# A change to a kernel

A Trainium2 kernel in raw Bass. Each change is traced through the code before it is run; then its result is given, and at the end why.

## The inputs

From the reference program:

~~~python
D_MODEL = 1024
BATCH = 1
SEQ = 128
DEPTH = 2
DEC_BATCH = 1
DEC_SEQ = 256
PAST_LEN = 128
GRID_W = 64
N_EVEN = (DEPTH + 1) // 2
N_ODD = DEPTH // 2
H_A = 4
DK_A = D_MODEL // 16
DV_A = D_MODEL // 8
GK_RANK = 16
GATE_TEMP = 16.0
H_B = 4
DK_B = D_MODEL // 16
DV_B = D_MODEL // 8
CHUNK = 64
REC_SIZES = (H_A * DK_A, H_A * DK_A, H_A * DV_A, H_A * DV_A, H_B * DK_B, H_B * DK_B, H_B * DV_B, H_B * DV_B, 2 * GK_RANK, 4 * H_B)
REC_IN = sum(REC_SIZES)
REC_OUT = H_A * DV_A + H_B * DV_B
HY_ORDER = 2
HY_EMB = 33
HY_BANDS = (HY_EMB - 1) // 2
HY_FFN = 64
HY_TARGET = 1e-2
HY_FAST_PCT = 0.3
HY_SLOW_PCT = 1.5
HY_MAX_DECAY = abs(math.log(HY_TARGET)) / HY_FAST_PCT
HY_MIN_DECAY = abs(math.log(HY_TARGET)) / HY_SLOW_PCT
N_GROUPS = 4
EXP_PER_GROUP = 4
N_EXPERTS = N_GROUPS * EXP_PER_GROUP
TOP_K = 2
D_EXPERT = D_MODEL // 2
N_MOD = 6
POS_THETA = 10000.0
EPS = 1e-6
kernel_name = 'hybrid_prefix_diffusion_gla_mlstm_hyena_hmoe'
~~~

The reference program's inputs, by name, type and shape:

~~~text
x_prompt: float32 [1, 128, 1024]
x_sample: float32 [1, 256, 1024]
state_gla: float32 [1, 1, 2, 4, 64, 128]
state_mlstm_c: float32 [1, 1, 2, 4, 64, 128]
state_mlstm_n: float32 [1, 1, 2, 4, 64]
state_mlstm_m: float32 [1, 1, 2, 4]
c: float32 [1, 1024]
c_ctx: float32 [1024]
norm1_w: float32 [2, 1024]
norm2_w: float32 [2, 1024]
norm_f_w: float32 [1024]
ada_w: float32 [2, 1024, 6144]
ada_b: float32 [2, 6144]
rec_w_in: float32 [1, 1024, 3120]
gla_gk_w: float32 [1, 2, 16, 256]
gla_gk_b: float32 [1, 2, 256]
mlstm_gate_b: float32 [1, 2, 2, 4]
gla_norm_w: float32 [1, 128]
mlstm_norm_w: float32 [1, 128]
rec_w_out: float32 [1, 1024, 1024]
hy_w_in: float32 [1, 1024, 3072]
hy_conv_w: float32 [1, 3, 3072]
hy_f_w1: float32 [1, 33, 64]
hy_f_b1: float32 [1, 64]
hy_f_freq1: float32 [1, 64]
hy_f_w2: float32 [1, 64, 64]
hy_f_b2: float32 [1, 64]
hy_f_freq2: float32 [1, 64]
hy_f_w3: float32 [1, 64, 4096]
hy_f_bias: float32 [1, 2, 1024]
hy_w_out: float32 [1, 1024, 1024]
moe_w_group: float32 [2, 1024, 4]
moe_b_group: float32 [2, 4]
moe_w_router: float32 [2, 1024, 16]
moe_b_router: float32 [2, 16]
moe_w_gate: float32 [2, 16, 1024, 512]
moe_w_up: float32 [2, 16, 1024, 512]
moe_w_down: float32 [2, 16, 512, 1024]
~~~

## The kernel

This version passes the check below. Parts that the changes do not touch are left out, as marked.

~~~python
import math
from contextlib import ExitStack
import numpy as np
import concourse.bass as bass
from concourse import mybir
F32 = mybir.dt.float32
U32 = mybir.dt.uint32
I32 = mybir.dt.int32
ALU = mybir.AluOpType
ACT = mybir.ActivationFunctionType
AX = mybir.AxisListType
P = 128
D = 1024
DC = D // P
LP, LS = 128, 256
T = LP + LS
NT = T // P
SEQS = [(0, LP), (LP, T)]
H = 4
DK, DV = 64, 128
RANK = 16
NMOD = 6
NG, EPG = 4, 4
NE = NG * EPG
CAP, STEP = 96, 32
NTILE = CAP // 32
FIXED = 3
# ... lines 28 to 41 stand in the diff
OVF = 3
XROWS = ROWS + OVF * NE * P
DE = D // 2
EPS = 1e-6
RING = 6
SLOT = 4096
NEG = -1.0e30
BIG = 1.0e4
V_CTX, V_C, V_N1, V_N2, V_NF, V_GKB, V_ADA, V_CONV = 0, 8, 16, 32, 48, 56, 60, 156
V_ALL = V_CONV + 72
def tables():
    i = np.arange(P)
    common = np.concatenate([
        np.eye(P), (i[:, None] < i[None, :]), np.tile(i, (P, 1)),
        i[:, None] + P * np.arange(NT)[None, :], np.tile([4, 3, 2, 1], (P, 1)),
        np.tile(ROWS - CAP + P * np.arange(NE), (P, 1))], axis=1).astype(np.float32)
    le, ge = i[:, None] <= i[None, :], i[:, None] >= i[None, :]
    zero = np.zeros((P, P))
# ... lines 60 to 72 left out
        return np.linspace(np.float32(a), np.float32(b), n, dtype=np.float32)
# ... lines 74 to 91 left out
def build(nc, A, O):
    ctx = ExitStack()
    with ctx:
# ... lines 95 to 97 left out
        def S(name):
            if name not in semaphores:
                semaphores[name] = ctx.enter_context(nc.semaphore(name))
            return semaphores[name]
        ring = sb("ring", [P, RING, SLOT])
# ... lines 103 to 105 left out
        ident, strict, iota = tc_[:, 0:P], tc_[:, P:2 * P], tc_[:, 2 * P:3 * P]
# ... lines 107 to 121 left out
        WORK = 19716
        work = sb("work", [P, WORK])
# ... lines 124 to 128 left out
        class Arena:
            def __init__(self):
                self.at, self.high = 0, 0
            def get(self, n, high=False, parts=P):
                if high:
                    a, self.high = self.high, self.high + n
                    assert self.high <= 2 * SLOT, self.high
                    return ring[0:parts, 4:6, :].rearrange("p a b -> p (a b)")[:, a:a + n]
                a, self.at = self.at, self.at + n
                assert self.at <= WORK, self.at
                return work[0:parts, a:a + n]
# ... lines 140 to 142 left out
        def claim(key, bank=None, keep=()):
# ... lines 144 to 153 left out
        def bank(key):
            return ps[jobs[key][0]]
# ... lines 156 to 159 left out
        def full(eng, key):
            b, use = jobs[key]
            eng.wait_ge(bank_full[b], use)
        def done(ins, key):
            ins.then_inc(bank_full[jobs[key][0]], 1)
        def free(ins, key):
            ins.then_inc(bank_free[jobs[key][0]], 1)
# ... lines 167 to 235 left out
        def claim_moe(l):
# ... lines 237 to 241 left out
            for p in range(NE):
# ... lines 243 to 248 left out
                for i in range(TILES[p]):
# ... lines 250 to 252 left out
                    claim((l, p, "Y", i), 4 + par)
# ... lines 254 to 303 left out
        def add_load(key, slot, src, last, wait=None):
# ... lines 305 to 359 left out
        adar = work[:, 18800:18800 + 512]
# ... lines 361 to 366 left out
        a.at = 0
# ... lines 368 to 411 left out
        a.at = 0
        stage = a.get(2 * NT * D)
        utok = a.get(NT * D).rearrange("p (j d) -> p j d", j=NT)
        ug = a.get(2 * D).rearrange("p (u d) -> p u d", u=2)
        a.at = 18436
# ... lines 417 to 426 left out
        rts = a.get(2 * P, parts=96)
        oh0 = a.get(NT * CAP).rearrange("p (j s) -> p j s", j=NT)
        a.at = 3840
        diag = a.get(2 * D).rearrange("p (v m n) -> p v m n", v=2, m=DC)
        a.at = 9216
        shift_bc = a.get(2 * D).rearrange("p (v d) -> p v d", v=2)
        a.at = 3072
        wrm = a.get(2 * DC * 32).rearrange("p (v k c) -> p v k c", v=2, k=DC)
        rkey, small, base, step_ = (a.get(NE) for _ in range(4))
        rank = a.get(RANKS)
        above = a.get(RANKS * RANKS).rearrange("p (e f) -> p e f", e=RANKS)
        assert a.at <= 3840
        extra = [uT.rearrange("p k t -> p (k t)")[:, k * D:(k + 1) * D] for k in range(3)] + [work[:, 11264:11264 + D]]
        shift_in = work[:, 2 * NT * D:3 * NT * D].rearrange("p (v d) -> p v d", v=3)
        b = Arena()
        xg = b.get(2 * DC * CAP).rearrange("p (u k s) -> p u k s", u=2, k=DC)
        sg = b.get(2 * P).rearrange("p (u n) -> p u n", u=2)
        hh = b.get(2 * P).rearrange("p (u n) -> p u n", u=2)
# ... lines 445 to 464 stand in the diff
        a = Arena()
        hsq = work[:, 2 * NT * D:3 * NT * D].rearrange("p (k t) -> p k t", k=DC)
        v_tok = a.get(NT * D).rearrange("p (j d) -> p j d", j=NT)
        x1_tok = a.get(NT * D).rearrange("p (j d) -> p j d", j=NT)
        x2T = a.get(DC * T).rearrange("p (k t) -> p k t", k=DC)
        hpm = a.get(6 * 512).rearrange("p (j s n) -> p j s n", j=NT, s=2)
        thy = a.get(14 * P)
        dcy = a.get(NT * D).rearrange("p (j n) -> p j n", j=NT)
        embT = a.get(T, parts=33)
        h1T = a.get(T, parts=64)
        h2T = a.get(T, parts=65)
        fprm = a.get(4, parts=64)
        hw1 = a.get(64, parts=33)
        hw2 = a.get(64, parts=64)
        assert a.at == 18436
        zall = a.get(2 * T)
        zc = zall.rearrange("p (u t) -> p u t", u=2)
        srt = zall[0:64, :].rearrange("p (u t) -> p u t", u=2)
# ... lines 483 to 493 left out
        def bc(ap, shape):
            return ap.to_broadcast(shape)
# ... lines 496 to 521 left out
        def _(sp):
            slot_last = [None] * RING
            def load(item):
# ... lines 525 to 527 left out
                elif isinstance(slot_last[slot], int):
                    p = NE - 2 + slot // 3
                    full(sp, (slot_last[slot], p, "GU", TILES[p] - 1))
# ... lines 531 to 538 left out
            def moe_loads(l):
# ... lines 540 to 543 left out
                def store(p):
                    u, n = p % 2, TILES[p]
                    for i in range(n):
                        evacuated(sp, (l, p, "Y", i))
                    dst = y_dram[BASES[p]:BASES[p] + CAPS[p], :].rearrange("(i t) (q n) -> q t i n", t=32, q=4)
                    for q in range(4):
                        sp.dma_start(dst[q], ysb[32 * q:32 * q + 32, u, 0:n, :]).then_inc(S(f"y{u}_stored"), 16)
                def expert_at(p):
                    if RANK_AT[p] is None:
                        return p
                    return sp.value_load(turns[0:1, RANK_AT[p]:RANK_AT[p] + 1], min_val=FIXED, max_val=NE - 1)
                def step(p):
                    u = p % 2
                    e = expert_at(p + 2)
                    ahead_by = 3 if p < AHEAD else 2
                    after = expert_at(p + ahead_by)
                    full(sp, (l, p, "GU", TILES[p] - 1))
                    if p == 0:
                        sp.wait_ge(S("rows1_loaded"), 16 * (l * (NE // 2) + 1))
                        sp.wait_ge(S("rows0_loaded"), 16 * (l * (NE // 2 - 1) + 1))
                    load_part(0, e, u)
                    load_part(1, e, u)
                    if p != AHEAD:
                        last_use = p + ahead_by - 3
                        full(sp, (l, last_use, "Y", TILES[last_use] - 1))
                        if last_use % 3 == 2:
# ... lines 570 to 576 stand in the diff
                    sp.dma_start(extra[3], src[:, 3, :]).then_inc(S("extra_loaded"), 16)
                if l == 0:
                    for slot in (0, 1, 4, 5, 2, 3):
                        if slot == 4:
                            full(sp, ("num", NT - 1, 1, 1))
                            full(sp, "shw")
                            sp.wait_ge(S("states_stored"), 16 * 14)
                        elif slot < 4 and slot_last[slot][0] == "ada_halves":
                            sp.wait_ge(S("ada_halves"), slot_last[slot][1])
                        elif slot < 4:
                            full(sp, slot_last[slot])
                        slot_last[slot] = None
                        load_part(slot % 3, slot // 3, slot // 3)
                    load_extra(2)
                else:
                    full(sp, ("inv", 3, 3))
                    for slot in (1, 3, 4, 5):
                        load_part(slot % 3, slot // 3, slot // 3)
                    for slot, m in ((2, 3), (0, DC - 1)):
                        full(sp, ("ho", m))
                        load_part(slot % 3, 0, 0)
                    load_extra(2)
                sp.wait_ge(S("turns_known"), l + 1)
                for p in range(NE - 2):
                    step(p)
                for slot in (0, 1, 3, 4):
                    slot_last[slot] = l
                for item in ahead[l]:
                    load(item)
# ... lines 606 to 612 stand in the diff
                    sp.wait_ge(S(f"token_rows_{j}"), 32 * (l + 1))
            def overflow_sp(l):
                sp.wait_ge(S("overflow_flag"), l + 1)
                over = sp.value_load(flag[0:1, 0:1], min_val=0, max_val=T + len(SMALLER) * STEP)
                with sp.If(over > CAP):
                    for p in PICKED:
                        evacuated(sp, (l, p, "Y", 0))
                    sp.nop().then_inc(S(f"over{l}_y_stored"), 16)
                    sp.wait_ge(S(f"over{l}_x_ready"), 1)
                    for c in range(OVF):
                        with sp.Fori(0, NE) as e:
                            n = e + NE * c
                            sp.wait_ge(S(f"over{l}_y_stored"), 16 * n + 16)
                            sp.dma_start(ug[:, 0, :], x_dram[ROWS:, :].rearrange("(e s) d -> e s d", s=P)[e + c * NE]).then_inc(S(f"over{l}_rows"), 16)
                            for kind in range(3):
                                k = 8 if kind < 2 else 4
                                sp.dma_start(ring[:, 1 + kind, :].rearrange("p (k n) -> p k n", k=k),
                                             moe_src(l, kind, e)).then_inc(S(f"over{l}_loaded"), 16)
                            sp.wait_ge(S(f"over{l}_y"), n + 1)
                            sp.dma_start(y_dram[ROWS:, :].rearrange("(e s) d -> e s d", s=P)[e + c * NE],
# ... lines 633 to 651 left out
        def _(pool):
# ... lines 653 to 696 left out
            for a0, p_, n in ((0, P, ROWS // P), (ROWS // P * P, ROWS % P, 1)):
                pool.dma_start(x_dram[a0:a0 + p_ * n, :].rearrange("(p a) (h n) -> p (a h) n", p=p_, n=512),
                               bc(zeros[0:p_].unsqueeze(1), [p_, 2 * n, 512])).then_inc(S("x_rows_cleared"), 16)
# ... lines 700 to 711 left out
            for l in range(2):
                for q in range(2):
                    pool.tensor_tensor(shw_in[:, :, 2 * l + q, :], wr[:, :, l, :],
                                       bc(ada[:, l, 3 * DC:4 * DC, q:q + 1], [P, DC, NG + NE]), ALU.mult).then_inc(S("shift_terms"), 1)
# ... lines 716 to 719 left out
            for d in range(2):
# ... lines 721 to 724 left out
                at = (LP - 1, 0)[d]
                pool.wait_ge(S("m_rows"), 1)
                pool.dma_start(O[5][0, 0, d].rearrange("(h o) -> h o", o=1), g36[32 * d:32 * d + 4, 2, at:at + 1]).then_inc(S("states_stored"), 16)
# ... lines 728 to 751 left out
                    pool.tensor_tensor(shift_bc[:, v, :].rearrange("p (k m r) -> p m r k", k=DC, m=DC),
                                       shift_in[:, v, :].rearrange("p (m r k) -> p m r k", m=DC, k=DC),
                                       shift_in[:, 2, :].rearrange("p (m r k) -> p m r k", m=DC, k=DC), ALU.add).then_inc(S("mod_rows_ready"), 1)
            def moe(l):
                pool.wait_ge(S("rows_known"), l + 1)
                if l == 0:
                    pool.wait_ge(S("x_rows_cleared"), 32)
                for n, j in enumerate(BY_ROWS):
                    pool.wait_ge(S("u_rows"), NT * l + n + 1)
                    for q in range(2):
                        pool.indirect_dma_start(x_dram, bass.IndirectOffsetOnAxis(ap=ridx[:, j, q:q + 1], axis=0),
                                                utok[:, j, :], None).then_inc(S("x_rows_stored"), 16)
                pool.wait_ge(S("x_rows_stored"), 16 * 2 * NT * (l + 1))
                for p in range(1, NE):
                    u, n = p % 2, CAPS[p]
                    if p >= 2:
                        full(pool, (l, p - 2, "X", 1))
                    pool.dma_start(ug[0:n, u, :], x_dram[BASES[p]:BASES[p] + n, :]).then_inc(S(f"rows{u}_loaded"), 16)
                def token_rows(written):
# ... lines 771 to 777 stand in the diff
                                                    bass.IndirectOffsetOnAxis(ap=(ridx, gidx)[l][:, j, q:q + 1], axis=0)).then_inc(S(f"token_rows_{j}"), 16)
                pool.wait_ge(S("overflow_flag"), l + 1)
                over = pool.value_load(flag[0:1, 0:1], min_val=0, max_val=T + len(SMALLER) * STEP)
                with pool.If(over > CAP):
                    for n in range(2 * NE * OVF):
                        pool.dma_start(x_dram[ROWS + 64 * n:ROWS + 64 * n + 64, :].rearrange("p (h n) -> p h n", h=2),
                                       bc(zeros[0:64].unsqueeze(1), [64, 2, 512])).then_inc(S(f"over{l}_cleared"), 16)
                    pool.wait_ge(S(f"over{l}_cleared"), 16 * 2 * NE * OVF)
                    for j in range(NT):
                        for q in range(2):
                            pool.indirect_dma_start(x_dram, bass.IndirectOffsetOnAxis(ap=ridx[:, j, q:q + 1], axis=0),
                                                    utok[:, j, :], None).then_inc(S(f"over{l}_scattered"), 16)
                    pool.wait_ge(S(f"over{l}_scattered"), 16 * 2 * NT)
                    pool.nop().then_inc(S(f"over{l}_x_ready"), 1)
                    pool.wait_ge(S(f"over{l}_y_stored"), 16 * NE * OVF + 16)
                    token_rows(y_dram)
                with pool.Else():
                    token_rows(y_dram[0:ROWS, :])
# ... lines 796 to 819 left out
        def _(act):
# ... lines 821 to 838 left out
            def ada_rows(l, pair):
# ... lines 840 to 845 left out
                free(act.copy(adar, bank(("adam", l, pair))[:]), ("adam", l, pair))
# ... lines 847 to 854 left out
            for j in range(NT):
                full(act, ("x", j, 0))
                free(act.copy(xT[:, 0:4, j * P:(j + 1) * P], bank(("x", j, 0))[:].rearrange("p (n t) -> p n t", n=4)), ("x", j, 0))
# ... lines 858 to 905 left out
            for k in range(4):
                full(act, ("keT", k))
                free(act.copy(ke_s[:, 2 * k:2 * k + 2, :], bank(("keT", k))[:, 0:2 * P].rearrange("p (a n) -> p a n", a=2)), ("keT", k))
# ... lines 909 to 919 left out
            act.copy(atok, bank("mtok")[:, 0:108].rearrange("p (j c) -> p j c", j=NT)).then_inc(S("atok"), 1)
# ... lines 921 to 924 left out
            free(act.copy(kbt, bank("kbt")[:, 0:2 * P].rearrange("p (a n) -> p a n", a=2)), "kbt")
# ... lines 926 to 934 left out
            for d in range(2):
                full(act, ("C", d))
                free(act.copy(Cout[:, d, :], bank(("C", d))[:, 0:258]), ("C", d))
            ada_rows(1, 0)
            def mixed(j, hf):
                full(act, ("mixT", j, hf))
                free(act.copy(uT[:, 4 * hf:4 * hf + 4, j * P:(j + 1) * P], bank(("mixT", j, hf))[:].rearrange("p (n t) -> p n t", n=4)), ("mixT", j, hf))
# ... lines 942 to 965 left out
            def spectrum(st, qs=range(6)):
                for q in qs:
                    full(act, ("K", st, q))
                    free(act.copy(Kf[st % 2][:, q, :], bank(("K", st, q))[:]), ("K", st, q))
# ... lines 970 to 972 left out
            def moe(l):
# ... lines 974 to 984 left out
                act.wait_ge(S("mod_rows_ready"), 2 * (l + 1))
                act.wait_ge(S("token_rstd"), l + 1)
                for j in range(NT):
                    for hf in range(2):
                        key = ("xt", l, j, hf)
                        full(act, key)
                        dst = utok[:, j, :].rearrange("p (k m r) -> p m r k", k=DC, m=DC)[:, 4 * hf:4 * hf + 4]
                        free(act.activation(dst, bank(key)[:].rearrange("p (m r k) -> p m r k", m=4, k=DC), ACT.Copy,
                                            scale=R1[6][:, j:j + 1]), key)
                act.wait_ge(S("exp_in"), l + 1)
                act.activation(R5[1], R5[0], ACT.Exp).then_inc(S("exp_out"), 1)
                def rows_in(p):
                    full(act, (l, p, "X", 0))
                    free(act.copy(xg[:, p % 2, 0:4, 0:CAPS[p]],
                                  bank((l, p, "X", 0))[:, 0:4 * CAP].rearrange("p (k s) -> p k s", k=4)[:, :, 0:CAPS[p]]), (l, p, "X", 0))
                def silu(p, i):
                    full(act, (l, p, "GU", i))
# ... lines 1002 to 1010 stand in the diff
                              bank((l, 0, "X", 1))[:, 0:4 * CAP].rearrange("p (k s) -> p k s", k=4)[:, :, 0:CAPS[0]]), (l, 0, "X", 1))
                for i in range(TILES[0]):
                    silu(0, i)
                for i in range(TILES[0] - 1):
                    rows_out(0, i)
                rows_in(1)
                for p in range(1, NE):
                    for i in range(TILES[p]):
                        silu(p, i)
                        if i:
                            rows_out(p, i - 1)
                        else:
                            rows_out(p - 1, TILES[p - 1] - 1)
                        if i == 0 and p < NE - 1:
                            rows_in(p + 1)
                        if i == min(1, TILES[p] - 1) and l == 1 and p in KEEP_AT:
                            n = KEEP_AT.index(p)
                            full(act, ("xk", n))
                            free(act.copy(x_tok[:, n // 2, n % 2 * 512:(n % 2 + 1) * 512], bank(("xk", n))[:]), ("xk", n))
                        if i == min(1, TILES[p] - 1) and l == 1 and p in PICK_AT:
                            n = PICK_AT.index(p)
                            full(act, ("pick", n))
                            free(act.copy(pick[:, n, :, :], bank(("pick", n))[:, 0:len(PICKED) * P].rearrange("p (i t) -> p i t", i=len(PICKED))), ("pick", n))
                rows_out(NE - 1, TILES[NE - 1] - 1)
                act.wait_ge(S("overflow_flag"), l + 1)
                over = act.value_load(flag[0:1, 0:1], min_val=0, max_val=T + len(SMALLER) * STEP)
                with act.If(over > CAP):
                    with act.Fori(0, NE * OVF) as n:
                        act.wait_ge(S(f"over{l}_x"), n + 1)
                        act.copy(xov[:, 0:4, :], ps[0][:].rearrange("p (k s) -> p k s", k=4)).then_inc(S(f"over{l}_xcopy"), 1)
# ... lines 1041 to 1043 left out
                        act.copy(yov[:, 0:512], ps[5][:]).then_inc(S(f"over{l}_ya"), 1)
# ... lines 1045 to 1075 left out
            for m in range(3 * DC):
# ... lines 1077 to 1080 left out
                if 1 <= m <= 2 * DC:
# ... lines 1082 to 1084 left out
                    free(act.copy(dst, bank(("zt", q))[:, 0:T].rearrange("p (j n) -> p j n", j=NT)), ("zt", q))
            for st in range(4):
                for r in range(2):
                    full(act, ("F", st, r))
                    free(act.copy(Fo[:, r, :], bank(("F", st, r))[:]), ("F", st, r))
# ... lines 1090 to 1099 left out
        def _(v):
# ... lines 1101 to 1115 left out
            def ada_cols(l, pair):
                key = ("adac", l, pair)
                at = V_ADA + l * NMOD * DC + 2 * DC * pair
                full(v, key)
                rows = bank(key)[:].rearrange("p (m q r) -> p m q r", m=4, q=4)[:, :, :, 0:2]
                bias = vecT[:, at:at + 2 * DC].rearrange("p (q m) -> p m q", m=4).unsqueeze(3)
                out = ada[:, l, 2 * DC * pair:2 * DC * (pair + 1), :].rearrange("p (q m) v -> p m q v", m=4)
                free(v.tensor_tensor(out, rows, bc(bias, [P, 4, 4, 2]), ALU.add), key)
            def gains(name):
# ... lines 1125 to 1129 left out
                v.scalar_tensor_tensor(mA[:], ada[:, l, (part + 1) * DC:(part + 2) * DC, :], 1.0,
                                       bc(vecT[:, NVEC[name]:NVEC[name] + DC].unsqueeze(2), [P, DC, 2]),
# ... lines 1132 to 1188 left out
            for m in range(4):
                for a0, a1 in SEQS:
# ... lines 1191 to 1193 left out
                    ins = v.tensor_tensor_scan(dst, bc(ones[:, 0:1], [P, a1 - a0]), src, 0.0, ALU.mult, ALU.add)
# ... lines 1195 to 1204 left out
            v.tensor_tensor(gt.rearrange("p m (j t) -> p (m j) t", j=NT), gt.rearrange("p m (j t) -> p (m j) t", j=NT),
                            bc(refs.rearrange("p m j -> p (m j)").unsqueeze(2), [P, 4 * NT, P]),
# ... lines 1207 to 1216 left out
            def scans(src, dst, op, init):
                for d in range(2):
                    for q, (a0, a1) in enumerate(SEQS):
# ... lines 1220 to 1223 left out
                        ins = v.tensor_tensor_scan(d_, bc(ones[r, 0:1], [4, a1 - a0]), s_, init(r, q), ALU.mult, op)
# ... lines 1225 to 1243 left out
            for d in range(2):
                for j in range(NT):
                    full(v, ("A", d, j))
                    free(v.copy_predicated(A_sb[:, d, j, :].rearrange("p (h t) -> p h t", h=H), bc(amask[d].unsqueeze(1), [P, H, P]),
# ... lines 1248 to 1345 left out
            def route_weights(l):
# ... lines 1347 to 1349 left out
                chain(v.scalar_tensor_tensor(mA[:], ada[:, l, 4 * DC:5 * DC, :], 1.0,
                                             bc(vecT[:, NVEC[f"moe{l}"]:NVEC[f"moe{l}"] + DC].unsqueeze(2), [P, DC, 2]),
                                             ALU.add, ALU.mult))
                chain(v.memset(wrm, 0.0))
                for q in range(2):
                    v.tensor_tensor(wrm[:, q, :, 0:NG + NE], wr[:, :, l, :], bc(mA[:, :, q:q + 1], [P, DC, NG + NE]), ALU.mult)
                for q in range(2):
                    ins = v.tensor_tensor(diag[:, q, :, :], bc(ident.unsqueeze(1), [P, DC, P]), bc(mA[:, :, q:q + 1], [P, DC, P]), ALU.mult)
# ... lines 1358 to 1363 left out
            for l in range(2):
                for j in range(NT):
                    at = (2 * l + min(j, 1)) * 20
                    ins = v.tensor_tensor(route_c[:, l, j, :], bank("shw")[:, at:at + 20], b20[:, l, :], ALU.add)
# ... lines 1368 to 1395 left out
            def first_of(out, vals, tmp, top):
                chain(v.tensor_reduce(top, vals, AX.X, ALU.max))
                chain(v.tensor_tensor(tmp, vals, bc(top.unsqueeze(2), [P, NT, 4]), ALU.is_equal))
                chain(v.tensor_tensor(tmp, tmp, bc(w4.unsqueeze(1), [P, NT, 4]), ALU.mult))
                chain(v.tensor_reduce(R1[9], tmp, AX.X, ALU.max))
                chain(v.tensor_tensor(out, tmp, bc(R1[9].unsqueeze(2), [P, NT, 4]), ALU.is_equal))
# ... lines 1402 to 1422 left out
            def moe(l):
# ... lines 1424 to 1432 left out
                free(v.tensor_tensor(lg, logits, bc(R1[6].unsqueeze(2), [P, NT, NG + NE]), ALU.mult), ("rtt", l))
# ... lines 1434 to 1437 left out
                o1, o2, t16, rows = R16
# ... lines 1439 to 1442 left out
                for p in range(1, FIXED):
                    v.memset(base[:, p:p + 1], float(BASES[p]))
                gl = lg[:, :, 0:NG]
                first_of(goh, gl, tmp, gmax)
                chain(v.tensor_tensor(R5[0][:, :, 0:4], gl, bc(gmax.unsqueeze(2), [P, NT, 4]), ALU.subtract))
                el = lg[:, :, NG:].rearrange("p j (g e) -> p j g e", g=NG)
                t44 = t16.rearrange("p j (g e) -> p j g e", g=NG)
                chain(v.tensor_tensor(t44, el, bc(goh.unsqueeze(3), [P, NT, NG, EPG]), ALU.mult))
# ... lines 1451 to 1454 left out
                v.tensor_tensor(R5[0][:, :, 4:5], m2.unsqueeze(2), m1.unsqueeze(2), ALU.subtract).then_inc(S("exp_in"), 1)
                g4 = goh.unsqueeze(3)
                for oh, dst in ((oh1, o1), (oh2, o2)):
                    chain(v.tensor_tensor(dst.rearrange("p j (g e) -> p j g e", g=NG), bc(g4, [P, NT, NG, EPG]),
                                          bc(oh.unsqueeze(2), [P, NT, NG, EPG]), ALU.mult))
# ... lines 1460 to 1470 left out
                for j in range(NT):
                    ins = v.tensor_scalar(oh0[:, j, :], iota[:, 0:CAP], pl[:, j, 0:1], mask[:, j, 0:1], ALU.is_equal, ALU.mult)
# ... lines 1473 to 1476 left out
                chain(v.scalar_tensor_tensor(rkey, cnt, float(NE), iota[:, 0:NE], ALU.mult, ALU.subtract))
                of, than = rkey[:, FIXED:].unsqueeze(1), rkey[:, FIXED:].unsqueeze(2)
                chain(v.tensor_tensor(above, bc(of, [P, RANKS, RANKS]), bc(than, [P, RANKS, RANKS]), ALU.is_gt))
                chain(v.tensor_reduce(rank, above, AX.X, ALU.add))
                late = above[:, 0, :]
                v.tensor_scalar(small[:, FIXED:], rank, float(SMALLER[0]), float(STEP), ALU.is_ge, ALU.mult)
                v.tensor_scalar(above[:, 1, :], rank, float(SMALLER[1]), float(STEP), ALU.is_ge, ALU.mult)
                v.tensor_scalar(above[:, 2, :], rank, -float(SMALLER[1]), 0.0, ALU.add, ALU.max)
                v.tensor_scalar(base[:, FIXED:], rank, float(CAP), float(FIXED * CAP), ALU.mult, ALU.add)
                chain(v.tensor_scalar(late, rank, -float(SMALLER[0]), 0.0, ALU.add, ALU.max))
                v.tensor_tensor(small[:, FIXED:], small[:, FIXED:], above[:, 1, :], ALU.add)
                chain(v.tensor_tensor(late, late, above[:, 2, :], ALU.add))
                chain(v.scalar_tensor_tensor(base[:, FIXED:], late, -float(STEP), base[:, FIXED:], ALU.mult, ALU.add))
                chain(v.tensor_tensor(step_, small, base, ALU.subtract))
                chain(v.tensor_tensor(step_, step_, obase, ALU.add))
                chain(v.tensor_tensor(rows, pl, bc(base.unsqueeze(1), [P, NT, NE]), ALU.add))
                chain(v.tensor_tensor(pl, pl, bc(small.unsqueeze(1), [P, NT, NE]), ALU.add))
                chain(v.scalar_tensor_tensor(t16, pl, float(CAP), bc(step_.unsqueeze(1), [P, NT, NE]), ALU.is_ge, ALU.mult))
                chain(v.tensor_tensor(rows, rows, t16, ALU.add))
                for c in range(1, OVF):
                    chain(v.tensor_scalar(t16, pl, float(CAP + c * P), float(NE * P - P), ALU.is_ge, ALU.mult))
                    chain(v.tensor_tensor(rows, rows, t16, ALU.add))
                for q, oh in ((0, o1), (1, o2)):
                    chain(v.tensor_tensor(t16, rows, oh, ALU.mult))
                    chain(v.tensor_reduce(R1[7 + q], t16, AX.X, ALU.add))
                    ins = v.tensor_copy(ridx[:, :, q:q + 1], R1[7 + q].unsqueeze(2))
# ... lines 1503 to 1508 left out
                chain(v.tensor_scalar(w1.unsqueeze(2), e5, 1.0, None, ALU.add))
                chain(v.tensor_tensor(w1, w1, esum, ALU.mult))
                chain(v.reciprocal(w1, w1))
                chain(v.tensor_tensor(w2.unsqueeze(2), w1.unsqueeze(2), e5, ALU.mult))
                rank0, expert = bc(rank[0:1].unsqueeze(1), [1, RANKS, RANKS]), bc(iota[0:1, FIXED:NE].unsqueeze(1), [1, RANKS, RANKS])
                chain(v.tensor_tensor(above[0:1], rank0, bc(iota[0:1, 0:RANKS].unsqueeze(2), [1, RANKS, RANKS]), ALU.is_equal))
                chain(v.tensor_tensor(above[0:1], above[0:1], expert, ALU.mult))
                chain(v.tensor_reduce(rank[0:1], above[0:1], AX.X, ALU.add))
                v.tensor_copy(turns[0:1], rank[0:1]).then_inc(S("turns_known"), 1)
                chain(v.tensor_tensor(cnt, cnt, small, ALU.add))
                chain(v.tensor_reduce(cmax[:, 0:1], cnt, AX.X, ALU.max))
                v.tensor_copy(flag, cmax[:, 0:1]).then_inc(S("overflow_flag"), 1)
                at2 = (R1[7], R1[8])
                def in_last(q):
                    chain(v.tensor_scalar(here[:, q, :], at2[q], float(BASES[PICKED[0]]), None, ALU.is_ge))
                    chain(v.tensor_scalar(slot[:, q, :], at2[q], float(ROWS), None, ALU.is_ge))
                    chain(v.tensor_tensor(here[:, q, :], here[:, q, :], slot[:, q, :], ALU.subtract))
                    chain(v.tensor_tensor(wl[:, q, :], (w1, w2)[q], here[:, q, :], ALU.mult))
                    chain(v.tensor_tensor((w1, w2)[q], (w1, w2)[q], wl[:, q, :], ALU.subtract))
                    chain(v.scalar_tensor_tensor(slot[:, q, :], at2[q], -float(BASES[PICKED[0]]), here[:, q, :], ALU.add, ALU.mult))
                    chain(v.tensor_tensor(here[:, q, :], at2[q], here[:, q, :], ALU.mult))
                    chain(v.tensor_tensor(at2[q], at2[q], here[:, q, :], ALU.subtract))
                    v.tensor_copy(gidx[:, :, q:q + 1], at2[q].unsqueeze(2))
# ... lines 1532 to 1538 stand in the diff
                        v.tensor_scalar(mix_w[:, 2 * j, :], ident, w1[:, j:j + 1], None, ALU.mult)
                        ins = v.tensor_scalar(mix_w[:, 2 * j + 1, :], ident, w2[:, j:j + 1], None, ALU.mult)
                    ins.then_inc(S("final_rows"), 1)
                def rows_in(p):
                    full(v, (l, p, "X", 1))
                    free(v.tensor_copy(xg[:, p % 2, 4:8, 0:CAPS[p]],
                                       bank((l, p, "X", 1))[:, 0:4 * CAP].rearrange("p (k s) -> p k s", k=4)[:, :, 0:CAPS[p]]), (l, p, "X", 1))
                def hidden(p, i):
                    par = (FIRST[p] + i) % 2
                    full(v, (l, p, "GU", i))
                    v.wait_ge(S("silu_out"), l * ALL_TILES + FIRST[p] + i + 1)
                    free(v.tensor_tensor(hh[:, par, :], bank((l, p, "GU", i))[:, P:2 * P], sg[:, par, :], ALU.mult), (l, p, "GU", i))
                def hidden_t(p, i):
                    full(v, (l, p, "HT", i))
                    free(v.tensor_copy(hT[:, (FIRST[p] + i) % 2, :], bank((l, p, "HT", i))[:, 0:P]), (l, p, "HT", i))
                hidden(0, 0)
                hidden(0, 1)
                hidden_t(0, 0)
# ... lines 1557 to 1559 left out
                for p in range(1, NE):
                    for i in range(TILES[p]):
                        if i:
                            hidden_t(p, i - 1)
                        else:
                            hidden_t(p - 1, TILES[p - 1] - 1)
                        hidden(p, i)
                        if i == min(1, TILES[p] - 1) and p < NE - 1:
# ... lines 1568 to 1572 left out
                hidden_t(NE - 1, TILES[NE - 1] - 1)
# ... lines 1574 to 1577 left out
                with v.If(over > CAP):
                    full(v, (l, NE - 1, "Y", TILES[NE - 1] - 1))
                    with v.Fori(0, NE * OVF) as n:
                        v.wait_ge(S(f"over{l}_x"), n + 1)
                        v.tensor_copy(xov[:, 4:8, :], ps[1][:].rearrange("p (k s) -> p k s", k=4)).then_inc(S(f"over{l}_xcopy"), 1)
# ... lines 1583 to 1644 left out
            for st, (c, od) in enumerate(STAGES):
# ... lines 1646 to 1651 left out
                v.tensor_tensor(Pr, Kgh, bc(Fs[:, :, 0:1, :], [P, 2, 2, 512]), ALU.mult)
                v.tensor_tensor(Pi, Kgh, bc(Fs[:, :, 1:2, :], [P, 2, 2, 512]), ALU.mult).then_inc(S("cross"), 1)
# ... lines 1654 to 1657 left out
                for q, out in ((4, Yp), (5, Yq)):
                    key = ("F", st, q)
                    full(v, key)
                    free(v.tensor_tensor(out, K[:, 4:6, :], bc(bank(key)[:].unsqueeze(1), [P, 2, 512]), ALU.mult), key)
# ... lines 1662 to 1683 left out
        def _(pe):
            def transposes(key, blocks):
                opened(pe, key)
                for at, src in blocks:
                    p, n = src.shape
                    ins = pe.transpose(bank(key)[0:n, at:at + p], src, ident[0:p, 0:p])
# ... lines 1690 to 1751 left out
            def wide(key, w, rows=P, fresh=None):
                opened(pe, key)
                for k in range(DC):
                    if fresh is not None:
                        u_ready(pe, fresh, k)
                    ins = pe.matmul(bank(key)[0:rows, 0:T], w(k), uT[:, k, :], start=(k == 0), stop=(k == DC - 1))
# ... lines 1758 to 1873 left out
            for h in range(H):
# ... lines 1875 to 1883 left out
                for d in range(2):
# ... lines 1885 to 1887 left out
                    done(pe.matmul(bank(key)[:, 0:T], bc(ident[0:36, r:r + 1], [36, P]), g36[:, 5, :], start=True, stop=True), key)
# ... lines 1889 to 1956 left out
            def first_taps(st):
                c, od = STAGES[st]
                key, at = ("hb", st), (2 * od + 1) * D + c * 512
                opened(pe, key)
                done(pe.matmul(bank(key)[64:65, :], h2T[0:64, 0:1], w3[0:64, at:at + 512], start=True, stop=True), key)
            def filters(st):
# ... lines 1963 to 1965 left out
                for j in range(NT):
                    for kind in range(2):
                        key = ("filt", st, j, kind)
                        opened(pe, key)
                        at = (2 * od + 1 - kind) * D + c * 512
                        done(pe.matmul(bank(key)[:], h2T[:, j * P:(j + 1) * P], w3[0:65, at:at + 512], start=True, stop=True), key)
# ... lines 1972 to 1983 left out
            def moe(l):
# ... lines 1985 to 2008 left out
                def rows_t(p, h):
                    u, n_ = p % 2, CAPS[p]
                    key = (l, p, "X", h)
                    if h == 0:
                        pe.wait_ge(S(f"rows{u}_loaded"), 16 * (l * (NE // 2 - 1 + u) + p // 2 + u))
                    opened(pe, key)
                    for n in range(4):
                        k = 4 * h + n
                        ins = pe.transpose(bank(key)[:, n * CAP:n * CAP + n_], ug[0:n_, u, k * P:(k + 1) * P], ident[0:n_, 0:n_])
                    done(ins, key)
                def gate_up(p, i, half):
# ... lines 2020 to 2028 left out
                    for k in range(4 * half, 4 * half + 4):
                        for q in range(4):
                            at = k * DE + q * P
                            ins = pe.matmul(bank(key)[32 * q:32 * q + 32, 0:2 * P].rearrange("p (a n) -> p a n", a=2),
                                            xg[:, u, k, 32 * i:32 * i + 32], ring[:, 3 * u:3 * u + 2, at:at + P],
# ... lines 2034 to 2041 left out
                def down(p, i):
                    key = (l, p, "Y", i)
                    n = (2, 5, None)[p % 3]
                    if i == 0 and n is None:
                        pe.wait_ge(S("extra_loaded"), 32 * (5 * l + p // 3 + 1))
                    elif i == 0:
                        pe.wait_ge(S(f"slot{n}_loaded"), 16 * (base[n] + 1 + p // 3))
                    evacuated(pe, (l, p, "HT", i))
                    opened(pe, key)
                    for k in range(4):
                        for q in range(4):
                            w = extra[k] if n is None else ring[:, n, k * D:(k + 1) * D]
                            ins = pe.matmul(bank(key)[32 * q:32 * q + 32, 0:256], hT[:, (FIRST[p] + i) % 2, 32 * k:32 * k + 32],
                                            w[:, q * 256:(q + 1) * 256], start=(k == 0), stop=(k == 3))
                    done(ins, key)
# ... lines 2057 to 2066 left out
                                            start=(n == 0 and q == 0), stop=(n == NT - 1 and q == 3))
                        if n == NT - 1:
                            done(ins, key)
                def both_halves(p, i):
                    gate_up(p, i, 0)
                    gate_up(p, i, 1)
                both_halves(0, 0)
                both_halves(0, 1)
                hidden_t(0, 0)
                both_halves(0, 2)
                hidden_t(0, 1)
                down(0, 0)
                down(0, 1)
                rows_t(1, 0)
                rows_t(1, 1)
                for p in range(1, NE):
                    for i in range(TILES[p]):
                        late = (p, i - 1) if i else (p - 1, TILES[p - 1] - 1)
# ... lines 2085 to 2091 stand in the diff
                                rows_t(p + 1, 1)
                        if i == min(1, TILES[p] - 1) and l == 1 and p in KEEP_AT:
                            n = KEEP_AT.index(p)
                            j = n // 2
                            transposes(("xk", n), [(m * P, xT[:, 4 * (n % 2) + m, j * P:(j + 1) * P]) for m in range(4)])
                        if i == min(1, TILES[p] - 1) and l == 1 and p in PICK_AT:
                            n = PICK_AT.index(p)
                            pe.wait_ge(S("final_rows"), 1)
                            transposes(("pick", n), [(t * P, pick_rows[:, n, t * P:(t + 1) * P]) for t in range(len(PICKED))])
                hidden_t(NE - 1, TILES[NE - 1] - 1)
                down(NE - 1, TILES[NE - 1] - 1)
                if l == 0:
                    loaded(pe, "w3")
                    pe.wait_ge(S("sin_out"), 2)
                    first_taps(0)
                pe.wait_ge(S("overflow_flag"), l + 1)
                over = pe.value_load(flag[0:1, 0:1], min_val=0, max_val=T + len(SMALLER) * STEP)
                with pe.If(over > CAP):
                    for i in range(TILES[NE - 1]):
                        evacuated(pe, (l, NE - 1, "Y", i))
                    with pe.Fori(0, NE * OVF) as n:
                        pe.wait_ge(S(f"over{l}_rows"), 16 * n + 16)
                        for k in range(DC):
                            ins = pe.transpose(ps[k // 4][:, (k % 4) * P:(k % 4 + 1) * P], ug[:, 0, k * P:(k + 1) * P], ident)
                        ins.then_inc(S(f"over{l}_x"), 1)
                        pe.wait_ge(S(f"over{l}_xcopy"), 2 * n + 2)
                        for kind in range(2):
                            pe.wait_ge(S(f"over{l}_loaded"), 48 * n + 48)
                            w = ring[:, 1 + kind, :].rearrange("p (k n) -> p k n", k=DC)
                            ins = accumulate(None, ps[2 + kind][:], [(xov[:, k, :], w[:, k, :]) for k in range(DC)])
# ... lines 2122 to 2153 left out
                    first_taps(3)
                    spectrum(0, K_ORDER[0][2:5])
                    rows_back(0)
                    spectrum(0, K_ORDER[0][5:])
                    rows_back(1)
                    rows_back(2)
                    for j in range(NT):
                        sumsq_block(j)
                    filters(1)
                    return
                if l == 1:
                    for j in range(NT):
                        evacuated(pe, ("pick", j))
                    for p in PICKED:
                        evacuated(pe, (l, p, "Y", 0))
                    def last_expert(j):
                        for i, p in enumerate(PICKED):
                            for q in range(4):
# ... lines 2172 to 2179 stand in the diff
                            for c in range(2):
                                ins = pe.matmul(bank(("cb", j, q))[:, 0:256], mix_w[:, 2 * j + c, :],
                                                last_rows[c][:, j, q * 256:(q + 1) * 256], start=False, stop=(c == 1))
                            done(ins, ("cb", j, q))
                    last_expert(0)
                    last_expert(1)
                    others(0)
                    others(1)
                    last_expert(2)
                    others(2)
            moe(0)
            def zt(m):
                evacuated(pe, ("z", m))
                z = zc[:, m % 2, :]
                sample = z[:, P:T].rearrange("p (t h) -> p h t", h=2)
                transposes(("zt", m), [(0, z[:, 0:P]), (P, sample[:, 0, :]), (2 * P, sample[:, 1, :])])
            for m in range(3 * DC):
                if m % 4 == 0:
# ... lines 2198 to 2217 left out
            def inverse(st):
# ... lines 2219 to 2226 left out
                for at, part in ((2 * P, odd), (P, even), (0, prompt)):
                    name, n = {2 * P: ("z_odd", st + 1), P: ("z_even", st + 1), 0: ("y_prompt", 2 * (st + 1))}[at]
                    pe.wait_ge(S(name), n)
                    for q in range(4):
                        key = ("inv", st, q)
                        if at == 2 * P:
                            opened(pe, key)
                        ins = accumulate(key, bank(key)[:, at:at + P], [(y[:, q * P:(q + 1) * P], tab) for tab, y in part])
                        if at == 0:
# ... lines 2236 to 2284 left out
~~~

## The check

Each version is built for the chip and then run in the instruction-level simulator with its race detector on. The run must end, and the outputs must be finite and agree with the reference within bounds. A version can fail by a data race, a semaphore race, a deadlock, NaN or inf, wrong values, a read of memory that it has not written, or a refusal by the build. The simulator fills memory that was never written with NaN and refuses most reads of bytes that still belong to an earlier tile.

## Change 1, to the kernel above

~~~diff
--- before.py
+++ after.py
@@ -28,14 +28,14 @@
 RANKS = NE - FIXED
 SMALLER = (5, 10)
 AHEAD = 4
-RANK_AT = [None] * FIXED + [0, 5, 10, 1, 6, 2, 7, 3, 8, 4, 9, 11, 12]
+RANK_AT = [None] * FIXED + [0, 5, 6, 1, 7, 2, 8, 3, 9, 4, 10, 11, 12]
 def rank_cap(r):
     return CAP - STEP * sum(r >= n for n in SMALLER)
 CAPS = [CAP if r is None else rank_cap(r) for r in RANK_AT]
 BASES = [p * CAP if r is None else FIXED * CAP + sum(rank_cap(n) for n in range(r)) for p, r in enumerate(RANK_AT)]
 ROWS = sum(CAPS)
-PICKED = (NE - 2, NE - 1)
-assert all(CAPS[p] == 32 for p in PICKED) and BASES[PICKED[0]] == ROWS - 64
+PICKED = (NE - 3, NE - 2, NE - 1)
+assert all(CAPS[p] == 32 for p in PICKED) and BASES[PICKED[0]] == ROWS - 32 * len(PICKED)
 TILES = [c // 32 for c in CAPS]
 FIRST = [sum(TILES[:p]) for p in range(NE)]
 ALL_TILES = sum(TILES)
@@ -445,20 +445,22 @@
         hT = b.get(2 * P).rearrange("p (u n) -> p u n", u=2)
         ysb = b.get(2 * NTILE * 256).rearrange("p (u i n) -> p u i n", u=2, i=NTILE)
         assert b.at <= 2 * NT * D
+        last_y = xg[:, 0, :, :].rearrange("p k s -> p (k s)")[:, 0:256]
         b = Arena()
+        b.at = 2 * NT * D
         xov = b.get(D).rearrange("p (k s) -> p k s", k=DC)
         sov = b.get(DE)
         hov = b.get(DE)
         hovT = b.get(DE)
         yov = utok[:, 0, :]
-        assert b.at <= 2 * NT * D
+        assert b.at <= 3 * NT * D
         x_out = work[:, 0:NT * D].rearrange("p (j d) -> p j d", j=NT)
         x_tok = work[:, 12288:12288 + NT * D].rearrange("p (j d) -> p j d", j=NT)
         gate_bc = work[:, 15360:15360 + 2 * D].rearrange("p (v d) -> p v d", v=2)
         nf_bc = work[:, 17408:17408 + D]
         mix_w = work[:, 5376:5376 + 2 * NT * P].rearrange("p (q n) -> p q n", q=2 * NT)
         pick = work[:, 3840:3840 + NT * len(PICKED) * P].rearrange("p (j i t) -> p j i t", j=NT, i=len(PICKED))
-        pick_rows = work[:, 4608:4608 + NT * len(PICKED) * P].rearrange("p (j n) -> p j n", j=NT)
+        pick_rows = work[:, 12288:12288 + NT * len(PICKED) * P].rearrange("p (j n) -> p j n", j=NT)
         spent = xT.rearrange("p k t -> p (k t)").rearrange("p (j d) -> p j d", j=NT)
         cmb = work[:, 0:2 * NT * D].rearrange("p (c j d) -> p c j d", c=2, j=NT)
         last_rows = [utok, ring[:, 5, 0:NT * D].rearrange("p (j d) -> p j d", j=NT)]
@@ -570,7 +572,8 @@
                             load_extra(after)
                         else:
                             load_part(2, after, last_use % 3)
-                    store(p)
+                    if l == 0 or p not in PICKED:
+                        store(p)
                 def load_extra(e):
                     src = moe_src(l, 2, e)
                     sp.dma_start(uT.rearrange("p k t -> p (k t)").rearrange("p (k n) -> p k n", k=3), src[:, 0:3, :]).then_inc(S("extra_loaded"), 16)
@@ -606,7 +609,7 @@
                     for n in range(4):
                         sp.dma_start(ring[64:65, 0, n * D:(n + 1) * D], A["hy_f_bias"][0, n // 2:n // 2 + 1, :]).then_inc(S("w3_row_loaded"), 16)
                 if l == 0:
-                    for p in PICKED:
+                    for p in PICKED[1:]:
                         store(p)
                 overflow_sp(l)
                 for j in range(NT):
@@ -771,7 +774,7 @@
                     if l == 1:
                         pool.wait_ge(S("final_rows"), 1)
                     for u in range(2):
-                        pool.wait_ge(S(f"y{u}_stored"), 4 * 16 * (NE // 2 * (l + 1) - l))
+                        pool.wait_ge(S(f"y{u}_stored"), 4 * 16 * (NE // 2 * (l + 1) - l * (1 + u)))
                     for j in range(NT):
                         for q in range(2):
                             pool.indirect_dma_start((cmb[:, q, j, :], last_rows[q][:, j, :])[l], None, written,
@@ -1002,9 +1005,10 @@
                     act.activation(sg[:, (FIRST[p] + i) % 2, :], bank((l, p, "GU", i))[:, 0:P], ACT.Silu).then_inc(S("silu_out"), 1)
                 def rows_out(p, i):
                     full(act, (l, p, "Y", i))
-                    if i == 0 and p // 2 + l:
+                    onchip = l == 1 and p == NE - 1
+                    if i == 0 and p // 2 + l and not onchip:
                         act.wait_ge(S(f"y{p % 2}_stored"), 64 * (p // 2 + l * (NE // 2)))
-                    free(act.copy(ysb[:, p % 2, i, :], bank((l, p, "Y", i))[:, 0:256]), (l, p, "Y", i))
+                    free(act.copy(last_y if onchip else ysb[:, p % 2, i, :], bank((l, p, "Y", i))[:, 0:256]), (l, p, "Y", i))
                 rows_in(0)
                 full(act, (l, 0, "X", 1))
                 free(act.copy(xg[:, 0, 4:8, 0:CAPS[0]],
@@ -1532,7 +1536,7 @@
                 def pick_table():
                     chain(v.tensor_tensor(slot[:, 0, :], slot[:, 0, :], slot[:, 1, :], ALU.add))
                     chain(v.tensor_tensor(wl[:, 0, :], wl[:, 0, :], wl[:, 1, :], ALU.add))
-                    local = bc(iota[:, 0:64].rearrange("p (i s) -> p i s", i=len(PICKED)).unsqueeze(2), [P, len(PICKED), 4, 32])
+                    local = bc(iota[:, 0:32 * len(PICKED)].rearrange("p (i s) -> p i s", i=len(PICKED)).unsqueeze(2), [P, len(PICKED), 4, 32])
                     for j in range(NT):
                         v.tensor_scalar(pick_rows[:, j, :].rearrange("p (i q s) -> p i q s", i=len(PICKED), q=4), local,
                                         slot[:, 0, j:j + 1], wl[:, 0, j:j + 1], ALU.is_equal, ALU.mult)
@@ -2085,7 +2089,10 @@
                         gate_up(p, i, 0)
                         hidden_t(*late)
                         gate_up(p, i, 1)
-                        down(*late)
+                        if i == 2:
+                            down(p, 0)
+                        if i != 1 or TILES[p] < 3:
+                            down(*late)
                         if i < 2 and p < NE - 1:
                             rows_t(p + 1, i)
                             if TILES[p] == 1:
@@ -2172,8 +2179,9 @@
                                 key = ("cb", j, q)
                                 if i == 0:
                                     opened(pe, key)
+                                rows = last_y if p == NE - 1 else ysb[:, p % 2, 0, :]
                                 pe.matmul(bank(key)[:, 0:256], pick[32 * q:32 * q + 32, j, i, :],
-                                          ysb[32 * q:32 * q + 32, p % 2, 0, :], start=(i == 0), stop=False)
+                                          rows[32 * q:32 * q + 32, :], start=(i == 0), stop=False)
                     def others(j):
                         pe.wait_ge(S(f"token_rows_{j}"), 32 * (l + 1))
                         for q in range(4):
~~~

### Trace

1. Hunks in order.
- `RANK_AT` is permuted; `PICKED` grows to (13, 14, 15).
- `last_y` is new, the first 256 floats of `xg[:, 0]`. `xov`, `sov`, `hov`, `hovT` move to work offset 6144. `pick` grows to 1152 floats; `pick_rows` moves to 12288.
- SP stores: p = 13 is skipped in layer 1, and the layer 0 tail stores only `PICKED[1:]`.
- Pool's `y{u}_stored` thresholds change.
- ACT's `rows_out` writes `last_y` for l = 1, p = 15 without the store wait.
- `pick_table` takes 96 columns of iota.
- PE delays `down(p, 0)` to i = 2 for three-tile experts, and `last_expert` reads `last_y`.

2. Capacities. Ranks at p = 3..15 are 0,5,6,1,7,2,8,3,9,4,10,11,12. CAPS = 96,96,96,96,64,64,96,64,96,64,96,64,96,32,32,32. The sum is 768 + 320 + 96 = 1184. BASES[13] = 288 + 480 + 320 = 1088 = 1184 - 96, so both asserts hold. TILES = 3,3,3,3,2,2,3,2,3,2,3,2,3,1,1,1. FIRST[13..15] = 34, 35, 36 and ALL_TILES = 37. The run-time `base` depends on rank alone, so it still agrees with BASES.

3. Do the store counts match? Each `store` adds 4 x 16 = 64. In layer 0, odd experts 1..15 give 8 x 64 = 512, with p = 13 stored by `step(13)` and 14 and 15 by `for p in PICKED[1:]`. Even experts also give 512. Pool's layer 0 wait is 64 * 8 = 512. In layer 1, even stores are p = 0..12 and 14 is skipped: 512 + 448 = 960 = 64 * (16 - 1). Odd stores are 1..11: 512 + 384 = 896 = 64 * (16 - 2). The counts agree.

4. `rows_out` waits in layer 1. For p = 13 the wait is 64 * (6 + 8) = 896, reached after p = 11. For p = 14 it is 64 * (7 + 8) = 960, reached after p = 12. For p = 15 the old wait would be 960 on `y1_stored`, never reached now; `not onchip` removes it. In layer 0, p = 15 waits 448, seven odd stores. No hang here.

5. PE order, middle trip p = 6 (three tiles). At i = 0, `down(5, 1)`. At i = 1, the guard `i != 1 or TILES[p] < 3` skips `down(6, 0)`. At i = 2, `down(6, 0)` then `down(6, 1)`; `down(6, 2)` follows at p = 7. Every down occurs once and in the old order. Last trips p = 13..15 have one tile and keep the old form.
Is `hT` overwritten early? (6,0) and (6,1) take opposite parities. (6,2) returns to the first slot, but its transpose is issued at p = 7, after both downs. The Trainium skill states that PE matmuls start and complete in program order, so the full on HT(6,2) covers `down(6, 0)`.

6. Does the delay hang ACT? At i = 1 ACT does `silu(6, 1)` before `rows_out(6, 0)`. PE needs hidden(6,1), which needs only that silu, and `gate_up(6, 2)` reuses the GU parity of tile 0, freed already by DVE. PE therefore reaches `down(6, 0)`. An "xk" or "pick" evacuation queued behind `rows_out(6, 0)` would be a cycle only if its bank were next needed by HT(p,1), GU(p,2) or Y(p,0). Those claims are left out, so nothing more is drawn from this.

7. The selection table. `in_last` compares with 1088 and 1184, giving slots 0..95; iota 0:96 in 3 x 32 covers them. `pick` takes 3840..4992, below `mix_w` at 5376. A pick bank holds 3 * 128 = 384 fp32, under 512. Shapes agree.

8. `pick_rows` at 12288..13440 lies on `x_tok` rows j = 0 and part of j = 1. ACT fills `x_tok` at `KEEP_AT`, PE reads `pick_rows` at `PICK_AT`. If all picks precede the first two or three keeps, the reuse is ordered by ACT's own evacuations; otherwise data is lost. Both lists are left out, so this stays open.

9. Overflow scratch. `xov` = work 6144..7168 = `utok[:, 0, :]` = `yov`. Does `xov` of trip n+1 meet the store of `yov` of trip n? SP waits `y_stored` 16n + 16 before loading rows; PE transposes after that load; ACT and DVE write `xov` after PE. The store is complete by then. Within a trip, `yov` is written after the Y product, which follows the gate and up products that read `xov`. This alias is ordered.

10. First life of `last_y`: floats 0..256, the slot of even experts. Expert 14 is the last to fill `xg[:, 0]`; its gate products precede Y(15) on PE, and ACT writes `last_y` only after `full(act, (l, p, "Y", i))`. PE reads after `evacuated(pe, (l, p, "Y", 0))`. The write is sound, and so is its first read.

11. Does `last_y` survive to the last read? `x_out = work[:, 0:NT*D]` has j = 0 on floats 0..1024, so `x_out[:, 0, 0:256]` is exactly `last_y`. PE's order is `last_expert(0)`, `last_expert(1)`, `others(0)`, `others(1)`, `last_expert(2)`, `others(2)`. After `others(0)` the sums ("cb", 0, q) are done, and their consumer may proceed. `last_expert(2)` still reads `last_y` for p = 15, after `others(1)` has waited for `token_rows_1`.
In the old layout the on-chip rows were `ysb` slot 0 at 2304..2560, inside x_out j = 2, and slot 1 at 3072, outside `x_out`. The j = 2 result itself follows `last_expert(2)`, so no further order was needed. Now token tile 0 needs one.

12. What could order it? The printed lines give PE only the cb bank frees and the token-row waits, neither of which makes the writer of `x_out[:, 0]` wait for `last_expert(2)`. The lines that write `x_out` are left out. If they finish tile by tile, tile 0 overwrites `last_y` beside or before PE's read: a race if it follows the bank free, wrong values if the evacuation itself writes there. If all tiles are normalised together after ("cb", 2, q), the change is safe.

13. Weighing. Counts, schedule and overflow alias close. The riskiest new access is the `last_y` read in `last_expert(2)`, with the `x_tok` alias second. PE's tile-by-tile order suggests a tile-by-tile finish, so a data race on `last_y` is the likelier failure, though the hidden tail leaves a pass well possible.

Verdict before the run: it fails with a data race (chance of passing: 45 in 100).

### Result

The version failed with a data race.

~~~text
RaceCondition: Single-core race (core 0)
WRITE(ring) without proper synchronization with prior op READ(ring) which is PE instruction #5219, but this WRITE is only synchronized with PE instructions through #5173. The current op is SDMA packets on SWDGE queue 0 (qPoolDynamic) engines 0,1,2,3,4,5,6,7,8,9,10,11,12,13,14,15 (#118 on engine 0).
Prior Instruction I-11694 :  PE Matmult wait:S[bank4_free]>=70 out=[dt.float32@ps4_set:[[512, 32], [1, 256]]] in=[dt.float32@ring_set+20480:[[24576, 128], [1, 256]], dt.float32@work_set+2048:[[19716, 128], [1, 32]]] start_tensor_calc=True stop_tensor_calc=False tile_size=(128, 32) tile_position=(0, 0) 
Current Instruction I-2118 :  PL DMACopy out=[dt.float32@ring_set+20480:[[24576, 128], [1, 1024]]] in=[dt.float32@y_rows_set:[[1024, 1184], [1, 1024]], dt.uint32@work_set+19029:[[19716, 128], [1, 1]], R[Pool_last_index_2116]] queue=qPoolDynamic mode=Copy oob_is_err=True cce_op=AluOpType.bypass single_packet=False ant_dge_precooked=False  update:S[token_rows_0]+=16
~~~

## Trying a fix

The current op, on qPoolDynamic, gathers 1024 floats into ring+20480, which is slot 5, as last_rows[1] of token tile 0. The prior PE Matmult reads slot 5 with hT at work+2048 into ps4: down(13, 0) of layer 1, as 13 % 3 = 1 and FIRST[13] = 34. Formerly layer 1 stored p = 13, so Pool's y1_stored count covered that product. The skipped store lowers the count to 896, reached by p = 11, and 960 on y0_stored ends at p = 12. Nothing then holds the gather behind down(13, 0). Pool needs that product's completion, which bank_full gives directly. The same lifetime slip likely threatens last_y: it lies in x_out tile 0, read until last_expert(2). The x_out writer is left out; ysb[:, 0, 1, :] lies in tile 2.

~~~diff
--- before.py
+++ after.py
@@ -446,5 +446,5 @@
         ysb = b.get(2 * NTILE * 256).rearrange("p (u i n) -> p u i n", u=2, i=NTILE)
         assert b.at <= 2 * NT * D
-        last_y = xg[:, 0, :, :].rearrange("p k s -> p (k s)")[:, 0:256]
+        last_y = ysb[:, 0, 1, :]
         b = Arena()
         b.at = 2 * NT * D
@@ -774,4 +774,5 @@
                     if l == 1:
                         pool.wait_ge(S("final_rows"), 1)
+                        full(pool, (l, PICKED[0], "Y", 0))
                     for u in range(2):
                         pool.wait_ge(S(f"y{u}_stored"), 4 * 16 * (NE // 2 * (l + 1) - l * (1 + u)))
~~~

The new wait puts every slot 5 gather after the last product that reads the slot, and PE needs nothing from Pool to reach it, so no cycle forms. The moved last_y takes 2560..2816; expert 12's store of it is covered by ACT's wait for 960 before expert 14, and it stays clear of x_out tiles 0 and 1. Left risks are the x_tok alias, whose left-out lists decide it, and final lines not printed. A pass is likely. Chance of passing: 83 in 100.

The patched version passed the check.

The run confirms the patched version in the simulator; it was not run on a chip. The wait on Y(13) cures the race. It also holds the q = 0 gathers into `utok`, although only the q = 1 gathers write slot 5 and need it. Moving `last_y` was a guess at the left-out `x_out` writer, and no run tested that hunk alone. "PE needs nothing from Pool to reach it" is false: Pool's earlier DMAs supply `rows1_loaded`. Pool issues them before it reaches the new wait, so that dependence still forms no cycle.

## Why change 1 failed

The rule that decides the case comes from the message, with the lost wait visible in the code: a DMA that overwrites weights has to be ordered after the last matmul that reads them. Before the change, Pool's wait for 64 × 15 included `store(13)`, which follows `evacuated` of Y(13). A chip could be harmed (not run): the Trainium skill's architecture page states that engines synchronise only through semaphores, while its DMA page states that the issuing sequencer does any such wait before the DMA is dispatched.

The trace in hindsight. The verdict was right, but by a wrong cause: the trace blamed `last_y`, while the message reports ring slot 5.

Step 3 recounted 512, 960 and 896 correctly but tested counts only, never asking what the old 960 on `y1_stored` protected.

Step 13 missed the reported race when it said: "The riskiest new access is the `last_y` read in `last_expert(2)`".

Steps 6, 8 and 12 rested on left-out lines, and the lean to tile-by-tile writing in 13 was a guess. Step 12's closing claim, that with all tiles normalised together "the change is safe", is false: the race on ring slot 5 does not depend on how `x_out` is written. The patched version moves `last_y` to floats 2560..2816, inside `x_out` j = 2, so step 11's suspect at j = 0 is gone; whether it would have raced was not run. Step 8's `x_tok` alias remains and passed the simulator.

To carry over. When a change drops a store and lowers the semaphore threshold to match, list every buffer reuse the old wait ordered, including weight slots later overwritten by a gather, and find another wait for each.
